# A change to a kernel

A Trainium2 kernel in Tile for eight cores. Each change is traced through the code before it is run; then its result is given, and at the end why.

## The inputs

From the reference program:

~~~python
D_MODEL = 1024
BATCH = 1
SEQ = 512
DEPTH = 2
CHUNK = 64
Q_BLOCK = 128
P_DIM = 256
MLA_HEADS = 8
MLA_NOPE = 64
MLA_ROPE = 32
MLA_V = 64
Q_LORA = 256
KV_LORA = 256
ROPE_BASE = 10000.0
SB_HEADS = 8
SB_DIM = 64
FOX_HEADS = 16
FOX_DIM = 64
D_FF = ((-(-8 * D_MODEL // 3)) + 255) // 256 * 256
DEEPNORM_ALPHA = (2.0 * DEPTH) ** 0.25
DEEPNORM_BETA = (8.0 * DEPTH) ** -0.25
N_EVEN = (DEPTH + 1) // 2
N_ODD = DEPTH // 2
IN_A = Q_LORA + KV_LORA + MLA_ROPE
IN_B = 3 * SB_HEADS * SB_DIM
IN_C = 3 * FOX_HEADS * FOX_DIM + FOX_HEADS
MIX_A = MLA_HEADS * MLA_V + SB_HEADS * SB_DIM
MIX_C = FOX_HEADS * FOX_DIM
kernel_name = "hybrid_mla_stickbreak_fox_deepnorm"
_drawn_inputs = setup_float32
def setup_float32(seed: int = 0) -> dict:
    key = jax.random.key(0)
    ks = iter(jax.random.split(key, 32))
    def dense(shape, fan_in, scale=1.0):
        return jax.random.normal(next(ks), shape, jnp.float32) * (fan_in ** -0.5) * scale
    def gain(shape):
        return 1.0 + 0.02 * jax.random.normal(next(ks), shape, jnp.float32)
    def bias(shape):
        return 0.02 * jax.random.normal(next(ks), shape, jnp.float32)
    return {
        "x": jax.random.normal(next(ks), (BATCH, SEQ, D_MODEL), jnp.float32),
        "p": jax.random.normal(next(ks), (DEPTH, BATCH, SEQ, P_DIM), jnp.float32),
        "a_w_in": dense((N_EVEN, D_MODEL, IN_A + IN_B), D_MODEL),
        "a_q_norm": gain((N_EVEN, Q_LORA)),
        "a_w_uq": dense((N_EVEN, Q_LORA, MLA_HEADS * (MLA_NOPE + MLA_ROPE)), Q_LORA),
        "a_kv_norm": gain((N_EVEN, KV_LORA)),
        "a_w_ukv": dense((N_EVEN, KV_LORA, MLA_HEADS * (MLA_NOPE + MLA_V)), KV_LORA),
        "a_w_out": dense((N_EVEN, MIX_A, D_MODEL), MIX_A, DEEPNORM_BETA),
        "c_w_in": dense((N_ODD, D_MODEL, IN_C), D_MODEL),
        "c_b_f": jax.random.uniform(next(ks), (N_ODD, FOX_HEADS), jnp.float32, 1.0, 4.0),
        "c_w_out": dense((N_ODD, MIX_C, D_MODEL), MIX_C, DEEPNORM_BETA),
        "ffn_w1": dense((DEPTH, D_MODEL, D_FF), D_MODEL),
        "ffn_w3": dense((DEPTH, D_MODEL, D_FF), D_MODEL),
        "ffn_w2": dense((DEPTH, D_FF, D_MODEL), D_FF, DEEPNORM_BETA),
        "ln1_g": gain((DEPTH, D_MODEL)),
        "ln1_b": bias((DEPTH, D_MODEL)),
        "ln2_g": gain((DEPTH, D_MODEL)),
        "ln2_b": bias((DEPTH, D_MODEL)),
        "ple_w_proj": dense((DEPTH, P_DIM, D_MODEL), P_DIM),
        "ple_w_gate": dense((DEPTH, D_MODEL, D_MODEL), D_MODEL),
        "ple_b_gate": bias((DEPTH, D_MODEL)),
    }
def setup_float32(seed=0):
    import zlib
    import numpy as np
    out = dict(_drawn_inputs(seed))
    spreads = {}
    factors = {'a_q_norm': 8.0, 'a_kv_norm': 8.0, 'ple_b_gate': 8.0}
    for name, (base, spread) in spreads.items():
        noise = np.random.default_rng([zlib.crc32(name.encode()), seed]).standard_normal(out[name].shape)
        drawn = base * np.exp(spread * noise) if base else spread * noise
        out[name] = __import__('jax').numpy.asarray(drawn.astype(out[name].dtype))
    for name, factor in factors.items():
        out[name] = (out[name] * factor).astype(out[name].dtype)
    return out
def setup_inputs():
    return {k: jnp.asarray(v).astype(jnp.bfloat16) for k, v in setup_float32(0).items()}
~~~

## The kernel

This version passes the check below. Parts that the changes do not touch are left out, as marked.

~~~python
import numpy as np
from concourse import mybir
import concourse.bass as bass
from concourse.kernels.custom_comms.mesh import tile_mesh_allgather_device, tile_mesh_alltoall_device
BF = mybir.dt.bfloat16
F32 = mybir.dt.float32
FP = mybir.dt.float16
AF = mybir.ActivationFunctionType
ALU = mybir.AluOpType
AX = mybir.AxisListType
SYNC = mybir.DependencyInfo(mybir.DependencyClass.Sync, mybir.DependencyReason.DATA)
RG = [list(range(8))]
ALL = ("core_a", "core_b", "hbm")
ALPHA = float(4.0 ** 0.25)
NEG = -1.0e30
def input_shard_spec():
    return {
        "a_w_uq": (None, None, ALL),
        "a_w_ukv": (None, None, ALL),
        "ffn_w1": (None, None, ALL),
        "ffn_w3": (None, None, ALL),
        "ffn_w2": (None, ALL, None),
    }
# ... lines 24 to 58 left out
    qrt = np.concatenate([c, c, s, s], axis=1).T
    return bfc, krt, np.ascontiguousarray(qrt).astype(np.float32)
BNAMES = ["ident", "negtri", "negones", "m_mla", "m_cau", "m_sbT", "m_01", "e4", "sel0", "sel1", "ah", "al", "tri", "gm", "misc"]
def kernel(tc, ins, outs):
    nc = tc.nc
    out = outs[0]
    pe, act, dve, pool = nc.tensor, nc.scalar, nc.vector, nc.gpsimd
    bfc, krt, qrt = _tables()
    import ml_dtypes
    d_id = nc.inline_tensor(np.ascontiguousarray(bfc[:, 0:128]).astype(ml_dtypes.bfloat16), name="c_id")
    d_bfc = nc.inline_tensor(np.ascontiguousarray(bfc[:, 128:]).astype(ml_dtypes.bfloat16), name="c_bf")
    d_krt = nc.inline_tensor(krt, name="c_krt")
    d_qrt = nc.inline_tensor(qrt, name="c_qrt")
    pid = nc.partition_id()
    with tc.sbuf_pool(name="sb", bufs=1) as sb, tc.psum_pool(name="ps", bufs=1) as ps:
        def T(shape, dt, name, tag=None, bufs=1):
            return sb.tile(shape, dt, name=name, tag=tag or name, bufs=bufs)
        EV = {}
        def PT(name, tag="S", shape=(128, 512), dt=F32):
            return ps.tile(list(shape), dt, name=name, tag=tag, bufs={"S": 3, "T": 2, "A": 3}[tag])
        def after(d, ev):
            if ev is not None:
                tc.add_manual_dep(d.ins, ev.ins.name, SYNC, reason="paced load")
        def ld(o, i, ev=None):
            d = nc.sync.dma_start(out=o, in_=i)
            after(d, ev)
            return d
        mk = T([1, 1], F32, "mk")
        def mark():
            return tc.keep_in_program_order(pool.memset(mk[:], 0.0))
        ci = T([128, 128], BF, "ci")
        cb = T([128, 128 * (len(BNAMES) - 1)], BF, "cb")
        C = {n: cb[:, (i - 1) * 128:i * 128] for i, n in enumerate(BNAMES)}
        C["ident"] = ci[:]
        idh = T([128, 128], FP, "idh")
        krs = T([64, 64], F32, "krs")
        qrs = T([128, 512], F32, "qrs")
        x_own = T([64, 1024], BF, "x_own")
# ... lines 97 to 100 left out
        wc = T([128, 8, 544], BF, "wc")
# ... lines 102 to 106 left out
        xoT = T([128, 8, 64], BF, "xoT")
        xsend = T([128, 2, 8, 32], BF, "xsend")
        xall0 = [T([128, 8, 8, 32], BF, "xin%d" % h, tag="xall%d" % h) for h in range(2)]
        tp = PT("tp_xo", "T", (128, 1024), BF)
        for k in range(8):
            pe.transpose(tp[:, k * 64:(k + 1) * 64], x_own[:, k * 128:(k + 1) * 128], C["ident"][0:64, 0:64])
        EV["xs"] = dve.tensor_copy(xsend[:].rearrange("p h k t -> p k h t"), tp[:, 0:512].rearrange("p (k h t) -> p k h t", k=8, h=2))
        dve.tensor_copy(xoT[:].rearrange("p k t -> p (k t)"), tp[:, 0:512])
        for h in range(2):
            tile_mesh_allgather_device(tc, xall0[h][:].rearrange("p r k t -> p r (k t)"), xsend[:, h].rearrange("p k t -> p (k t)"),
                                       "R p f -> S p R f", replica_groups=RG, stream="AB"[h])
        wsb = T([128, 8, 3, 64], BF, "wsb")
        for j in range(3):
            ld(wsb[:, :, j, :], ins["a_w_in"][0][:, bass.ds(pid * 64 + 544 + 512 * j, 64)].rearrange("(k p) n -> p k n", p=128), EV["xs"])
        ld(cb[:], d_bfc[:, :], EV["xs"])
        uq = T([128, 2, 96], BF, "uq")
        ukv = T([128, 2, 128], BF, "ukv")
        gq = T([128, 2, 2], BF, "gq")
        ld(gq[:, 0, :], ins["a_q_norm"][0].rearrange("(f p) -> p f", p=128), EV["xs"])
        ld(gq[:, 1, :], ins["a_kv_norm"][0].rearrange("(f p) -> p f", p=128), EV["xs"])
        ld(uq[:], ins["a_w_uq"][0].rearrange("(f p) n -> p f n", p=128), EV["xs"])
        ld(ukv[:], ins["a_w_ukv"][0].rearrange("(f p) n -> p f n", p=128), EV["xs"])
        wout, gate, proj, w1, w3, w2 = {}, {}, {}, {}, {}, {}
        vec4 = T([4, 5, 2, 256], BF, "vec4")
        p_own = T([128, 256], BF, "p_own")
# ... lines 132 to 134 left out
        nhalf = T([128, 1], F32, "nhalf")
# ... lines 136 to 146 left out
        def p_wout(l):
            wout[l] = t = T([128, 8, 1024], BF, "wout%d" % l, tag="wout")
            if l == 0:
                v = ins["a_w_out"][0].rearrange("(j r p) n -> j p r n", j=2, p=64)
                return [(t[j * 64:(j + 1) * 64, q * 4:q * 4 + 4, :], v[j][:, q * 4:q * 4 + 4, :]) for q in range(2) for j in range(2)]
            v = ins["c_w_out"][0].rearrange("(k p) n -> p k n", p=128)
            return [(t[:, q:q + 2, :], v[:, q:q + 2, :]) for q in range(0, 8, 2)]
        def p_big(dst, key, name, src, tag, nk=8, step=2):
# ... lines 155 to 157 left out
        def p_w13(l):
            r = []
            for d, n in ((w1, "w1"), (w3, "w3")):
                d[l] = t = T([128, 8, 352], BF, "%s_%d" % (n, l), tag=n)
                v = ins["ffn_" + n][l].rearrange("(k p) n -> p k n", p=128)
                r += [(t[:, q * 4:q * 4 + 4, :], v[:, q * 4:q * 4 + 4, :]) for q in range(2)]
            return r
# ... lines 165 to 168 left out
        def p_vec():
            return [(vec4[:, j, :, :], ins[n].rearrange("l (g f) -> g l f", g=4))
                    for j, n in enumerate(["ln1_g", "ln1_b", "ln2_g", "ln2_b", "ple_b_gate"])]
# ... lines 172 to 180 left out
        def fetch(ev, *lists):
            for l in lists:
                for o, i in l:
                    ld(o, i, ev)
        pool.tensor_copy(idh[:], C["ident"])
        pool.tensor_scalar(out=aid[:], in0=C["ident"], scalar1=ALPHA, scalar2=None, op0=ALU.mult)
        uqs = T([128, 2, 128], FP, "uqs")
        ukvs = T([128, 2, 128], FP, "ukvs")
        gqf = T([128, 2, 2], F32, "gqf")
        def prep_small():
            dve.tensor_copy(gqf[:], gq[:])
            for f in range(2):
                dve.tensor_scalar(out=uqs[:, f, 0:96], in0=uq[:, f, :], scalar1=gqf[:, 0, f:f + 1], scalar2=float(96.0 ** -0.5), op0=ALU.mult, op1=ALU.mult)
                dve.tensor_scalar(out=uqs[:, f, 96:112], in0=uqs[:, f, 80:96], scalar1=-1.0, scalar2=None, op0=ALU.mult)
                dve.tensor_copy(uqs[:, f, 112:128], uqs[:, f, 64:80])
                dve.tensor_scalar(out=ukvs[:, f, :], in0=ukv[:, f, :], scalar1=gqf[:, 1, f:f + 1], scalar2=None, op0=ALU.mult)
            dve.tensor_copy(tri[:], C["tri"])
            dve.tensor_copy(gmat[:], C["gm"])
            dve.tensor_copy(nmask[:], C["misc"][:, 0:1])
        cps = PT("cps", "A")
        for k in range(8):
            st, sp_ = (k == 0), (k == 7)
            pe.matmul(cps[0:64, 0:256], xoT[:, k, :], wc[:, k, 0:256], start=st, stop=sp_, skip_group_check=True)
            pe.matmul(cps[64:128, 0:256], xoT[:, k, :], wc[:, k, 256:512], start=st, stop=sp_, skip_group_check=True)
        kps_ = PT("krps", "A")
        for k in range(8):
            pe.matmul(kps_[0:64, 0:32], xoT[:, k, :], wc[:, k, 512:544], start=(k == 0), stop=(k == 7))
        junk = T([128, 256], BF, "junk", bufs=2)
        ss = T([128, 1], F32, "ss")
        act.activation(junk[:], cps[:, 0:256], AF.Square, scale=1.0 / 16, accum_out=ss[:])
        msq = T([128, 1], F32, "msq")
        dve.tensor_scalar(out=msq[:], in0=ss[:], scalar1=1e-6, scalar2=None, op0=ALU.add)
        rr = T([128, 1], F32, "rr")
        pool.tensor_tensor(out=rr[:], in0=msq[:], in1=nhalf[:], op=ALU.pow)
        krt_ = T([64, 128], FP, "krtile")
        pool.memset(krt_[:, 0:64], 0.0)
        ka = T([64, 32], F32, "ka")
        kb_ = T([64, 32], F32, "kb_")
        dve.tensor_tensor(out=ka[:], in0=kps_[0:64, 0:32], in1=krs[:, 0:32], op=ALU.mult)
        dve.tensor_tensor(out=kb_[:, 0:16], in0=kps_[0:64, 16:32], in1=krs[:, 32:48], op=ALU.mult)
        dve.tensor_tensor(out=kb_[:, 16:32], in0=kps_[0:64, 0:16], in1=krs[:, 48:64], op=ALU.mult)
        dve.tensor_tensor(out=krt_[:, 64:96], in0=ka[:], in1=kb_[:], op=ALU.add)
        dve.tensor_tensor(out=krt_[:, 96:128], in0=ka[:], in1=kb_[:], op=ALU.add)
        cn = T([128, 256], FP, "cn")
        dve.tensor_scalar(out=cn[:], in0=cps[:, 0:256], scalar1=rr[:, 0:1], scalar2=None, op0=ALU.mult)
        tp = PT("tp_c", "T", (128, 1024), FP)
        for f in range(2):
            pe.transpose(tp[:, f * 128:(f + 1) * 128], cn[:, f * 128:(f + 1) * 128], idh[:])
        pe.transpose(tp[:, 256:320], krt_[:], idh[0:64, 0:64])
        cT = T([128, 320], FP, "cT")
        ev_c = dve.tensor_copy(cT[:], tp[:, 0:320])
        cTa = T([128, 8, 320], FP, "cTa")
        tile_mesh_allgather_device(tc, cTa[:], cT[:], "R p f -> S p R f", replica_groups=RG, stream="A")
        EV["c"] = ev_c
        prep_small()
        qTs, kTs = T([64, 512], BF, "qTs"), T([64, 512], BF, "kTs")
        vs = T([128, 4, 64], BF, "vs")
        qTm, kTm = T([128, 512], FP, "qTm"), T([128, 512], FP, "kTm")
        vm = T([128, 4, 64], FP, "vm")
        qTf, kTf = T([128, 512], BF, "qTf"), T([128, 512], BF, "kTf")
        vf = T([128, 4, 128], BF, "vf")
        sp4 = T([128, 4, 4], F32, "sp4")
        spc = T([128, 3, 4], F32, "spc")
        a4 = T([4, 512], BF, "a4")
        sbsp = {}
        vb = T([128, 5, 2, 256], F32, "vb")
        def prep_vectors():
            for j in range(4):
                t = PT("vps%d" % j, "A")
                pe.matmul(t[:], C["e4"][0:4, :], vec4[:, j].rearrange("p l f -> p (l f)"), start=True, stop=True)
                (act.copy if j % 2 else dve.tensor_copy)(vb[:, j].rearrange("p l f -> p (l f)"), t[:])
        pT = T([128, 2, 128], BF, "pT")
        phalf = {}
        def prep_p():
            tp = PT("tp_p", "T", (128, 1024), BF)
            for f in range(2):
                pe.transpose(tp[:, f * 128:(f + 1) * 128], p_own[:, f * 128:(f + 1) * 128], C["ident"])
            dve.tensor_copy(pT[:].rearrange("p f t -> p (f t)"), tp[:, 0:256])
            for l in range(2):
                for h in range(2):
                    t = PT("pp%d%d" % (l, h), "A")
                    i = l * 2 + h
                    for f in range(2):
                        for g in range(4):
                            pe.matmul(t[g * 32:(g + 1) * 32, 0:256], pT[:, f, i * 32:(i + 1) * 32], proj[l][:, f, g * 256:(g + 1) * 256],
                                      start=(f == 0), stop=(f == 1), tile_position=(0, g * 32), skip_group_check=True)
                    d = T([128, 256], F32, "ph%d%d" % (l, h))
                    act.activation(d[:], t[:, 0:256], AF.Copy, scale=0.5)
                    phalf[l, h] = d
        def sb_qkv(h):
            hs = slice(h * 256, (h + 1) * 256)
            xa = xall0[h]
            qk = PT("sbqk", "S")
            for k in range(8):
                pe.matmul(qk[:, 0:256].rearrange("p (r t) -> p r t", r=8), wsb[:, k, 0:2, :].rearrange("p j n -> p (j n)"), xa[:, :, k, :], start=(k == 0), stop=(k == 7))
            act.activation(qTs[:, hs], qk[0:64, 0:256], AF.Copy, scale=0.125)
            dve.tensor_copy(kTs[:, hs], qk[64:128, 0:256])
            v = PT("sbv", "S")
            for b in range(2):
                for k in range(8):
                    for r in range(4):
                        pe.matmul(v[r * 32:(r + 1) * 32, b * 64:(b + 1) * 64], xa[:, b * 4 + r, k, :], wsb[:, k, 2, :],
                                  start=(k == 0 and b == 0), stop=(k == 7), tile_position=(0, r * 32), skip_group_check=True)
            dve.tensor_copy(vs[:, h * 2:h * 2 + 2, :].rearrange("p b n -> p (b n)"), v[:, 0:128])
        def sb_softplus(h):
            Z = {}
            nkb = h * 2 + 2
            for pr in range(nkb // 2):
                z = PT("sbz%d" % pr, "SA"[h])
                for j in range(2):
                    kb = pr * 2 + j
                    c0 = 128 if kb == h * 2 + 1 else 0
                    Z[kb] = (z, j * 256, c0)
                    pe.matmul(z[:, j * 256 + c0:(j + 1) * 256], kTs[:, kb * 128:(kb + 1) * 128], qTs[:, h * 256 + c0:(h + 1) * 256],
                              start=(j == 0), stop=False, skip_group_check=True)
            sp = T([128, nkb, 256], BF, "sbsp%d" % h)
            for kb in range(nkb):
                z, o, c0 = Z[kb]
                act.activation(sp[:, kb, c0:256], z[:, o + c0:o + 256], AF.Softplus)
                if kb >= h * 2:
                    dve.tensor_tensor(out=sp[:, kb, c0:c0 + 128], in0=sp[:, kb, c0:c0 + 128], in1=C["m_01"], op=ALU.mult)
            sbsp[h] = (sp, Z, nkb)
        def sb_exp(h):
            sp, Z, nkb = sbsp[h]
            A = T([128, nkb, 256], BF, "sba%d" % h)
            for kb in range(nkb - 1, -1, -1):
# ... lines 307 to 317 left out
                else:
                    act.activation(A[:, o:o + 2, :].rearrange("p k t -> p (k t)"), z[:, 0:512], AF.Exp)
            sbsp[h] = (A, Z, nkb)
        def sb_pv(h, O):
            A, Z, nkb = sbsp[h]
            for kb in range(nkb):
                c0 = Z[kb][2]
                pe.matmul(O[64:128, c0:256], vs[:, kb, :], A[:, kb, c0:256], start=(kb == 0), stop=(kb == nkb - 1), skip_group_check=True)
        def mla_qkv(h):
            hs = slice(h * 256, (h + 1) * 256)
            def cr(f, j):
                o = f * 128 + j * 64 + h * 32
                return cTa[:, :, o:o + 32]
            qp = PT("mq", "S")
            for f in range(2):
                pe.matmul(qp[:, 0:256].rearrange("p (r t) -> p r t", r=8), uqs[:, f, :], cr(f, 0), start=(f == 0), stop=(f == 1))
            act.copy(qTm[0:64, hs], qp[0:64, 0:256])
# ... lines 335 to 347 left out
        def softmax_block(h, b, q_ap, k_ap, mask, aug, v_of, O, o0, nm):
            Q = h * 2 + b
            n = (Q + 1) * 128
            S = PT("S" + nm, "S")
            pe.matmul(S[:, 0:n], q_ap, k_ap(n), start=True, stop=False, skip_group_check=True)
            if aug is not None:
                pe.matmul(S[:, 0:n], aug, a4[:, 0:n], start=False, stop=False, skip_group_check=True)
# ... lines 355 to 358 left out
            P = T([128, 512], dt_, "P", bufs=4)
            act.activation(P[:, 0:n], S[:, 0:n], AF.Exp, bias=st[:, 1:2], accum_out=st[:, 2:3])
            dve.reciprocal(st[:, 3:4], st[:, 2:3])
            dve.tensor_scalar(out=P[:, 0:n], in0=P[:, 0:n], scalar1=st[:, 3:4], scalar2=None, op0=ALU.mult)
            tp = PT("tp_P", "T", (128, 1024), dt_)
            for kb in range(Q + 1):
                pe.transpose(tp[:, kb * 128:(kb + 1) * 128], P[:, kb * 128:(kb + 1) * 128], id_)
            Pt = T([128, 512], dt_, "Pt", bufs=4)
            if b == 0:
                dve.tensor_copy(Pt[:, 0:n], tp[:, 0:n])
            else:
                act.copy(Pt[:, 0:n], tp[:, 0:n])
            for kb in range(Q + 1):
                pe.matmul(O[o0:o0 + 64, b * 128:(b + 1) * 128], v_of(kb), Pt[:, kb * 128:(kb + 1) * 128],
                          start=(kb == 0), stop=(kb == Q), skip_group_check=True)
        xw = {}
        def exch_o(h, l, O):
            s = T([128, 256], BF, "osend%d" % h)
            EV["o", h, l] = dve.tensor_copy(s[:], O[:, 0:256])
            r = T([128, 8, 32], BF, "orecv%d_%d" % (h, l))
            tile_mesh_alltoall_device(tc, r[:], s[:].rearrange("p (s t) -> p s t", s=8), replica_groups=RG, stream="AB"[h])
            return r
        def layer_norm(Y, l, which, h):
            st6 = T([128, 6], F32, "st6", bufs=2)
            dve.bn_stats(st6[:], Y[:, 0:256])
            st2 = T([128, 2], F32, "st2", bufs=2)
            dve.bn_aggr(st2[:], st6[:])
            dve.scalar_tensor_tensor(out=st2[:, 1:2], in0=st2[:, 0:1], scalar=st2[:, 0:1], in1=st2[:, 1:2], op0=ALU.mult, op1=ALU.add)
            pe.matmul(Y[:, 256:258], gmat[:], st2[:], start=False, stop=True, skip_group_check=True)
            ms = T([128, 4], F32, "ms", bufs=2)
            dve.tensor_copy(ms[:, 0:2], Y[:, 256:258])
            dve.scalar_tensor_tensor(out=ms[:, 2:3], in0=ms[:, 0:1], scalar=ms[:, 0:1], in1=ms[:, 1:2], op0=ALU.mult, op1=ALU.subtract, reverse1=True)
# ... lines 391 to 393 left out
            dve.scalar_tensor_tensor(out=t[:], in0=Y[:, 0:256], scalar=ms[:, 0:1], in1=vb[:, which * 2, l, :], op0=ALU.subtract, op1=ALU.mult)
            xb = T([128, 256], BF, "xb", bufs=2)
            dve.scalar_tensor_tensor(out=xb[:], in0=t[:], scalar=rs[:, 0:1], in1=vb[:, which * 2 + 1, l, :], op0=ALU.mult, op1=ALU.add)
            def full():
                x = T([128, 256], F32, "xres%d" % h, bufs=2)
                dve.scalar_tensor_tensor(out=x[:], in0=t[:], scalar=rs[:, 0:1], in1=vb[:, which * 2 + 1, l, :], op0=ALU.mult, op1=ALU.add)
                return x
            return xb, full
        def to_featmajor(xb, h, nm):
            tp = PT("tp_" + nm, "T", (128, 1024), BF)
            for c in range(2):
                pe.transpose(tp[:, c * 128:(c + 1) * 128], xb[:, c * 128:(c + 1) * 128], C["ident"])
            s = T([128, 2, 4, 32], BF, "fm%d" % h, bufs=2)
            EV["x", h] = dve.tensor_copy(s[:].rearrange("p c g t -> p (c g t)"), tp[:, 0:256])
            return s
        def gather_fm(s, h):
            r = T([128, 8, 2, 4, 32], BF, "xall%d" % h, bufs=1)
            tile_mesh_allgather_device(tc, r[:].rearrange("p r c g t -> p r (c g t)"), s[:].rearrange("p c g t -> p (c g t)"),
                                       "R p f -> S p R f", replica_groups=RG, stream="AB"[h])
            return r
        def out_proj(h, l, r, xres):
            Y = PT("Y", "A")
# ... lines 416 to 428 left out
        def ffn(h, l, xa):
            u = T([128, 3, 256], BF, "u%d" % h)
            for m in range(3):
                M = 128 if m < 2 else 96
                ab = PT("ab", "S")
                for j, w in enumerate((w1[l], w3[l])):
                    for kc in range(8):
                        g, c = kc // 2, kc % 2
# ... lines 437 to 442 left out
                dve.scalar_tensor_tensor(out=u[0:M, m, :], in0=v[0:M, :], scalar=0.5, in1=ab[0:M, 256:512], op0=ALU.mult, op1=ALU.mult)
            s = T([128, 8, 8, 32], BF, "fsend%d" % h)
            for bp in range(4):
                f2 = PT("f2", "S")
                for m in range(3):
                    M = 128 if m < 2 else 96
                    for j in range(2):
# ... lines 450 to 459 left out
            tile_mesh_alltoall_device(tc, r[:].rearrange("p r b t -> p r (b t)"), s[:].rearrange("p s b t -> p s (b t)"), replica_groups=RG, stream="AB"[h])
            return r
        def ffn_sum(h, r, xres):
            Y = PT("Y2", "A")
# ... lines 464 to 471 left out
        def ple(h, l, x2, fm):
# ... lines 473 to 481 left out
            dve.scalar_tensor_tensor(out=th[:], in0=th[:], scalar=1.0, in1=phalf[l, h][:], op0=ALU.add, op1=ALU.mult)
            xb = T([128, 256], BF, "xb", bufs=2)
            dve.tensor_tensor(out=xb[:], in0=th[:], in1=x2[:], op=ALU.add)
            def full():
                x3 = T([128, 256], F32, "xres%d" % h, bufs=2)
                dve.tensor_tensor(out=x3[:], in0=th[:], in1=x2[:], op=ALU.add)
                return x3
            return xb, full
        def fox_qkv(h, xa):
# ... lines 491 to 496 left out
                    pe.matmul(qk[:, j * 256:(j + 1) * 256].rearrange("p (r t) -> p r t", r=8), wfx[:, kc, j * 128:(j + 1) * 128], rh(kc), start=(kc == 0), stop=(kc == 7), skip_group_check=True)
            act.activation(qTf[:, hs], qk[:, 0:256], AF.Copy, scale=0.125)
            dve.tensor_copy(kTf[:, hs], qk[:, 256:512])
            v = PT("fv", "S")
            for b in range(2):
                pe.matmul(v[:, b * 130:b * 130 + 130], onesrow[:], bfb[:], start=True, stop=False, skip_group_check=True)
                for kc in range(8):
# ... lines 504 to 510 left out
            for b in range(2):
                Q = h * 2 + b
                if Q == 0:
                    dve.tensor_copy(spc[:, 0, :], sp4[:, 0, :])
                elif Q < 3:
                    dve.tensor_tensor(out=spc[:, Q, :], in0=spc[:, Q - 1, :], in1=sp4[:, Q, :], op=ALU.add)
            c4 = PT("c4", "A")
            for b in range(2):
                Q = h * 2 + b
                if Q:
                    pe.matmul(c4[0:4, b * 128:(b + 1) * 128], spc[:, Q - 1, :], ones32[:], start=(b == 0), stop=False, skip_group_check=True)
                pe.matmul(c4[0:4, b * 128:(b + 1) * 128], sp4[:, Q, :], tri[:], start=(Q == 0), stop=True, skip_group_check=True)
            hi = T([4, 256], BF, "hi4", bufs=2)
            dve.tensor_copy(hi[:], c4[0:4, 0:256])
            dve.scalar_tensor_tensor(out=a4[:, hs], in0=hi[:], scalar=nmask[0:4, :], in1=c4[0:4, 0:256], op0=ALU.mult, op1=ALU.add)
        def half_prog(h):
            sb_qkv(h)
            sb_softplus(h)
            yield
            sb_exp(h)
            mla_qkv(h)
            O = PT("O", "A")
            for b in range(2):
                Q = h * 2 + b
                softmax_block(h, b, qTm[:, Q * 128:(Q + 1) * 128], lambda n: kTm[:, 0:n], C["m_mla"], None, lambda kb: vm[:, kb, :], O, 0, "m")
            sb_pv(h, O)
            r = exch_o(h, 0, O)
            loads("o0", h)
            xres = None
            for l in range(2):
                yield
                Y = out_proj(h, l, r, xres)
                xb, full = layer_norm(Y, l, 0, h)
                xa = gather_fm(to_featmajor(xb, h, "x1"), h)
                x1 = full()
                loads("x1_%d" % l, h)
                yield
                fr = ffn(h, l, xa)
                loads("f%d" % l, h)
                yield
                Y = ffn_sum(h, fr, x1)
                xb, full = layer_norm(Y, l, 1, h)
                fm = to_featmajor(xb, h, "x2")
                x2 = full()
                xb, full = ple(h, l, x2, fm)
                if l == 0:
                    xa = gather_fm(to_featmajor(xb, h, "x3"), h)
                    xres = full()
                    loads("x3", h)
                    yield
                    fox_qkv(h, xa)
                    O = PT("O", "A")
                    for hd in range(2):
                        for b in range(2):
                            Q = h * 2 + b
                            softmax_block(h, b, qTf[hd * 64:(hd + 1) * 64, Q * 128:(Q + 1) * 128], lambda n, hd=hd: kTf[hd * 64:(hd + 1) * 64, 0:n],
                                          C["m_cau"], C["sel%d" % hd][0:4, :], lambda kb, hd=hd: vf[:, kb, hd * 64:(hd + 1) * 64], O, hd * 64, "f")
                    r = exch_o(h, 1, O)
                    loads("o1", h)
            fin = T([128, 8, 256], BF, "xall%d" % h, bufs=1)
            tile_mesh_allgather_device(tc, fin[:], xb[:], "R p f -> S p R f", replica_groups=RG, stream="AB"[h])
            for g in range(4):
                (nc.sync if g % 2 else act).dma_start(out=out[0, h * 256:(h + 1) * 256, g * 256:(g + 1) * 256].rearrange("(r t) f -> t r f", r=8), in_=fin[g * 32:(g + 1) * 32])
        pend = {}
        def loads(stage, h):
# ... lines 576 to 585 left out
                fetch(EV["x", 1], w[:2])
            elif key == ("f0", 0):
                fetch(EV["f", 0], pend["wout1"][2:])
                prep_p()
            elif key == ("f0", 1):
                w = pend["w13"] = p_w13(1)
                fetch(EV["f", 1], w[:2])
# ... lines 593 to 598 left out
                fetch(EV["o", 0, 1], pend["gate1"][:2])
            elif key == ("o1", 1):
                fetch(EV["o", 1, 1], pend["gate1"][2:])
        A_, B_ = half_prog(0), half_prog(1)
        def step(g):
            try:
                next(g)
                return True
            except StopIteration:
                return False
        fetch(EV["c"], [(qrs[64:128, :], d_qrt[:, :])], p_wout(0), p_vec(), p_w13(0))
        step(A_)
        step(B_)
        step(A_)
        prep_vectors()
        la = lb = True
        while la or lb:
            lb = step(B_)
            la = step(A_)
~~~

## The check

Each version is built for the chip and then run in the instruction-level simulator with its race detector on. The run must end, and the outputs must be finite and agree with the reference within bounds. A version can fail by a data race, a semaphore race, a deadlock, NaN or inf, wrong values, a read of memory that it has not written, or a refusal by the build. The simulator fills memory that was never written with NaN and refuses most reads of bytes that still belong to an earlier tile. Tile gives a tile its slot at its first write; tiles of one tag take their slots in the order in which the code first writes them, while other ready work may be reordered; a deadlock over slots is found when the kernel is built.

## Change 1, to the kernel above

~~~diff
--- before.py
+++ after.py
@@ -59,10 +59,56 @@
     qrt = np.concatenate([c, c, s, s], axis=1).T
     return bfc, krt, np.ascontiguousarray(qrt).astype(np.float32)
 BNAMES = ["ident", "negtri", "negones", "m_mla", "m_cau", "m_sbT", "m_01", "e4", "sel0", "sel1", "ah", "al", "tri", "gm", "misc"]
+class PEW:
+    def __init__(self, eng):
+        self.eng, self.t = eng, 0.0
+    def _cost(self, o, rhs, mul):
+        n = 1
+        for d in o.shape[1:]:
+            n *= d
+        c = max(n / 2400.0, 0.027) + 0.002
+        if rhs.dtype == F32:
+            c *= 4
+        self.t += c * mul
+    def matmul(self, o, l, r, **kw):
+        m = o.shape[0]
+        self._cost(o, r, m / 128.0 if m in (32, 64) else 1.0)
+        return self.eng.matmul(o, l, r, **kw)
+    def transpose(self, o, i, ident):
+        self._cost(o, i, 1.0)
+        return self.eng.transpose(o, i, ident)
+class Proc:
+    def __init__(self, gen, ready=0.0, parent=None, rank=0):
+        self.gen, self.ready, self.parent, self.kids, self.rank = gen, ready, parent, 0, rank
+def run_procs(pe, procs, idle):
+    live = list(procs)
+    while live:
+        p = min(live, key=lambda q: (max(q.ready, pe.t), q.ready, q.rank))
+        if p.ready > pe.t:
+            idle(p.ready - pe.t)
+            pe.t = max(pe.t, p.ready)
+        try:
+            y = next(p.gen)
+        except StopIteration:
+            live.remove(p)
+            if p.parent is not None:
+                p.parent.kids -= 1
+                p.parent.ready = max(p.parent.ready, pe.t)
+                if p.parent.kids == 0:
+                    live.append(p.parent)
+            continue
+        if isinstance(y, list):
+            live.remove(p)
+            p.kids, p.ready = len(y), pe.t
+            live.extend(Proc(g, pe.t, p, p.rank + j * 0.01) for j, g in enumerate(y))
+        elif isinstance(y, tuple):
+            p.ready = max(pe.t, y[1])
+        else:
+            p.ready = pe.t + y
 def kernel(tc, ins, outs):
     nc = tc.nc
     out = outs[0]
-    pe, act, dve, pool = nc.tensor, nc.scalar, nc.vector, nc.gpsimd
+    pe, act, dve, pool = PEW(nc.tensor), nc.scalar, nc.vector, nc.gpsimd
     bfc, krt, qrt = _tables()
     import ml_dtypes
     d_id = nc.inline_tensor(np.ascontiguousarray(bfc[:, 0:128]).astype(ml_dtypes.bfloat16), name="c_id")
@@ -75,7 +121,7 @@
             return sb.tile(shape, dt, name=name, tag=tag or name, bufs=bufs)
         EV = {}
         def PT(name, tag="S", shape=(128, 512), dt=F32):
-            return ps.tile(list(shape), dt, name=name, tag=tag, bufs={"S": 3, "T": 2, "A": 3}[tag])
+            return ps.tile(list(shape), dt, name=name, tag=tag, bufs={"S": 3, "T": 2, "A": 2, "D": 1}[tag])
         def after(d, ev):
             if ev is not None:
                 tc.add_manual_dep(d.ins, ev.ins.name, SYNC, reason="paced load")
@@ -83,9 +129,6 @@
             d = nc.sync.dma_start(out=o, in_=i)
             after(d, ev)
             return d
-        mk = T([1, 1], F32, "mk")
-        def mark():
-            return tc.keep_in_program_order(pool.memset(mk[:], 0.0))
         ci = T([128, 128], BF, "ci")
         cb = T([128, 128 * (len(BNAMES) - 1)], BF, "cb")
         C = {n: cb[:, (i - 1) * 128:i * 128] for i, n in enumerate(BNAMES)}
@@ -107,25 +150,6 @@
         xoT = T([128, 8, 64], BF, "xoT")
         xsend = T([128, 2, 8, 32], BF, "xsend")
         xall0 = [T([128, 8, 8, 32], BF, "xin%d" % h, tag="xall%d" % h) for h in range(2)]
-        tp = PT("tp_xo", "T", (128, 1024), BF)
-        for k in range(8):
-            pe.transpose(tp[:, k * 64:(k + 1) * 64], x_own[:, k * 128:(k + 1) * 128], C["ident"][0:64, 0:64])
-        EV["xs"] = dve.tensor_copy(xsend[:].rearrange("p h k t -> p k h t"), tp[:, 0:512].rearrange("p (k h t) -> p k h t", k=8, h=2))
-        dve.tensor_copy(xoT[:].rearrange("p k t -> p (k t)"), tp[:, 0:512])
-        for h in range(2):
-            tile_mesh_allgather_device(tc, xall0[h][:].rearrange("p r k t -> p r (k t)"), xsend[:, h].rearrange("p k t -> p (k t)"),
-                                       "R p f -> S p R f", replica_groups=RG, stream="AB"[h])
-        wsb = T([128, 8, 3, 64], BF, "wsb")
-        for j in range(3):
-            ld(wsb[:, :, j, :], ins["a_w_in"][0][:, bass.ds(pid * 64 + 544 + 512 * j, 64)].rearrange("(k p) n -> p k n", p=128), EV["xs"])
-        ld(cb[:], d_bfc[:, :], EV["xs"])
-        uq = T([128, 2, 96], BF, "uq")
-        ukv = T([128, 2, 128], BF, "ukv")
-        gq = T([128, 2, 2], BF, "gq")
-        ld(gq[:, 0, :], ins["a_q_norm"][0].rearrange("(f p) -> p f", p=128), EV["xs"])
-        ld(gq[:, 1, :], ins["a_kv_norm"][0].rearrange("(f p) -> p f", p=128), EV["xs"])
-        ld(uq[:], ins["a_w_uq"][0].rearrange("(f p) n -> p f n", p=128), EV["xs"])
-        ld(ukv[:], ins["a_w_ukv"][0].rearrange("(f p) n -> p f n", p=128), EV["xs"])
         wout, gate, proj, w1, w3, w2 = {}, {}, {}, {}, {}, {}
         vec4 = T([4, 5, 2, 256], BF, "vec4")
         p_own = T([128, 256], BF, "p_own")
@@ -197,42 +221,72 @@
             dve.tensor_copy(tri[:], C["tri"])
             dve.tensor_copy(gmat[:], C["gm"])
             dve.tensor_copy(nmask[:], C["misc"][:, 0:1])
-        cps = PT("cps", "A")
-        for k in range(8):
-            st, sp_ = (k == 0), (k == 7)
-            pe.matmul(cps[0:64, 0:256], xoT[:, k, :], wc[:, k, 0:256], start=st, stop=sp_, skip_group_check=True)
-            pe.matmul(cps[64:128, 0:256], xoT[:, k, :], wc[:, k, 256:512], start=st, stop=sp_, skip_group_check=True)
-        kps_ = PT("krps", "A")
-        for k in range(8):
-            pe.matmul(kps_[0:64, 0:32], xoT[:, k, :], wc[:, k, 512:544], start=(k == 0), stop=(k == 7))
-        junk = T([128, 256], BF, "junk", bufs=2)
-        ss = T([128, 1], F32, "ss")
-        act.activation(junk[:], cps[:, 0:256], AF.Square, scale=1.0 / 16, accum_out=ss[:])
-        msq = T([128, 1], F32, "msq")
-        dve.tensor_scalar(out=msq[:], in0=ss[:], scalar1=1e-6, scalar2=None, op0=ALU.add)
-        rr = T([128, 1], F32, "rr")
-        pool.tensor_tensor(out=rr[:], in0=msq[:], in1=nhalf[:], op=ALU.pow)
-        krt_ = T([64, 128], FP, "krtile")
-        pool.memset(krt_[:, 0:64], 0.0)
-        ka = T([64, 32], F32, "ka")
-        kb_ = T([64, 32], F32, "kb_")
-        dve.tensor_tensor(out=ka[:], in0=kps_[0:64, 0:32], in1=krs[:, 0:32], op=ALU.mult)
-        dve.tensor_tensor(out=kb_[:, 0:16], in0=kps_[0:64, 16:32], in1=krs[:, 32:48], op=ALU.mult)
-        dve.tensor_tensor(out=kb_[:, 16:32], in0=kps_[0:64, 0:16], in1=krs[:, 48:64], op=ALU.mult)
-        dve.tensor_tensor(out=krt_[:, 64:96], in0=ka[:], in1=kb_[:], op=ALU.add)
-        dve.tensor_tensor(out=krt_[:, 96:128], in0=ka[:], in1=kb_[:], op=ALU.add)
-        cn = T([128, 256], FP, "cn")
-        dve.tensor_scalar(out=cn[:], in0=cps[:, 0:256], scalar1=rr[:, 0:1], scalar2=None, op0=ALU.mult)
-        tp = PT("tp_c", "T", (128, 1024), FP)
-        for f in range(2):
-            pe.transpose(tp[:, f * 128:(f + 1) * 128], cn[:, f * 128:(f + 1) * 128], idh[:])
-        pe.transpose(tp[:, 256:320], krt_[:], idh[0:64, 0:64])
-        cT = T([128, 320], FP, "cT")
-        ev_c = dve.tensor_copy(cT[:], tp[:, 0:320])
+        EXG = {}
         cTa = T([128, 8, 320], FP, "cTa")
-        tile_mesh_allgather_device(tc, cTa[:], cT[:], "R p f -> S p R f", replica_groups=RG, stream="A")
-        EV["c"] = ev_c
-        prep_small()
+        wsb = T([128, 8, 3, 64], BF, "wsb")
+        uq = T([128, 2, 96], BF, "uq")
+        ukv = T([128, 2, 128], BF, "ukv")
+        gq = T([128, 2, 2], BF, "gq")
+        def proc_c():
+            yield ("at", 13.0)
+            tp = PT("tp_xo", "T", (128, 1024), BF)
+            for k in range(8):
+                pe.transpose(tp[:, k * 64:(k + 1) * 64], x_own[:, k * 128:(k + 1) * 128], C["ident"][0:64, 0:64])
+            EV["xs"] = dve.tensor_copy(xsend[:].rearrange("p h k t -> p k h t"), tp[:, 0:512].rearrange("p (k h t) -> p k h t", k=8, h=2))
+            dve.tensor_copy(xoT[:].rearrange("p k t -> p (k t)"), tp[:, 0:512])
+            for h in range(2):
+                tile_mesh_allgather_device(tc, xall0[h][:].rearrange("p r k t -> p r (k t)"), xsend[:, h].rearrange("p k t -> p (k t)"),
+                                           "R p f -> S p R f", replica_groups=RG, stream="AB"[h])
+            for j in range(3):
+                ld(wsb[:, :, j, :], ins["a_w_in"][0][:, bass.ds(pid * 64 + 544 + 512 * j, 64)].rearrange("(k p) n -> p k n", p=128), EV["xs"])
+            ld(cb[:], d_bfc[:, :], EV["xs"])
+            ld(gq[:, 0, :], ins["a_q_norm"][0].rearrange("(f p) -> p f", p=128), EV["xs"])
+            ld(gq[:, 1, :], ins["a_kv_norm"][0].rearrange("(f p) -> p f", p=128), EV["xs"])
+            ld(uq[:], ins["a_w_uq"][0].rearrange("(f p) n -> p f n", p=128), EV["xs"])
+            ld(ukv[:], ins["a_w_ukv"][0].rearrange("(f p) n -> p f n", p=128), EV["xs"])
+            yield ("at", 15.0)
+            cps = PT("cps", "A")
+            kps_ = PT("krps", "A")
+            for q in range(2):
+                for k in range(q * 4, q * 4 + 4):
+                    st, sp_ = (k == 0), (k == 7)
+                    pe.matmul(cps[0:64, 0:256], xoT[:, k, :], wc[:, k, 0:256], start=st, stop=sp_, skip_group_check=True)
+                    pe.matmul(cps[64:128, 0:256], xoT[:, k, :], wc[:, k, 256:512], start=st, stop=sp_, skip_group_check=True)
+                for k in range(q * 4, q * 4 + 4):
+                    pe.matmul(kps_[0:64, 0:32], xoT[:, k, :], wc[:, k, 512:544], start=(k == 0), stop=(k == 7))
+                if q == 0:
+                    yield ("at", 16.6)
+            junk = T([128, 256], BF, "junk", bufs=2)
+            ss = T([128, 1], F32, "ss")
+            act.activation(junk[:], cps[:, 0:256], AF.Square, scale=1.0 / 16, accum_out=ss[:])
+            msq = T([128, 1], F32, "msq")
+            dve.tensor_scalar(out=msq[:], in0=ss[:], scalar1=1e-6, scalar2=None, op0=ALU.add)
+            rr = T([128, 1], F32, "rr")
+            pool.tensor_tensor(out=rr[:], in0=msq[:], in1=nhalf[:], op=ALU.pow)
+            krt_ = T([64, 128], FP, "krtile")
+            pool.memset(krt_[:, 0:64], 0.0)
+            ka = T([64, 32], F32, "ka")
+            kb_ = T([64, 32], F32, "kb_")
+            dve.tensor_tensor(out=ka[:], in0=kps_[0:64, 0:32], in1=krs[:, 0:32], op=ALU.mult)
+            dve.tensor_tensor(out=kb_[:, 0:16], in0=kps_[0:64, 16:32], in1=krs[:, 32:48], op=ALU.mult)
+            dve.tensor_tensor(out=kb_[:, 16:32], in0=kps_[0:64, 0:16], in1=krs[:, 48:64], op=ALU.mult)
+            dve.tensor_tensor(out=krt_[:, 64:96], in0=ka[:], in1=kb_[:], op=ALU.add)
+            dve.tensor_tensor(out=krt_[:, 96:128], in0=ka[:], in1=kb_[:], op=ALU.add)
+            cn = T([128, 256], FP, "cn")
+            dve.tensor_scalar(out=cn[:], in0=cps[:, 0:256], scalar1=rr[:, 0:1], scalar2=None, op0=ALU.mult)
+            yield 2.5
+            tp = PT("tp_c", "T", (128, 1024), FP)
+            for f in range(2):
+                pe.transpose(tp[:, f * 128:(f + 1) * 128], cn[:, f * 128:(f + 1) * 128], idh[:])
+            pe.transpose(tp[:, 256:320], krt_[:], idh[0:64, 0:64])
+            cT = T([128, 320], FP, "cT")
+            ev_c = dve.tensor_copy(cT[:], tp[:, 0:320])
+            tile_mesh_allgather_device(tc, cTa[:], cT[:], "R p f -> S p R f", replica_groups=RG, stream="C")
+            EXG["c"] = pe.t + 4.8
+            prep_small()
+            fetch(ev_c, [(qrs[64:128, :], d_qrt[:, :])], p_wout(0), p_vec(), p_w13(0))
+            yield ("at", 30.0)
+            prep_vectors()
         qTs, kTs = T([64, 512], BF, "qTs"), T([64, 512], BF, "kTs")
         vs = T([128, 4, 64], BF, "vs")
         qTm, kTm = T([128, 512], FP, "qTm"), T([128, 512], FP, "kTm")
@@ -243,6 +297,7 @@
         spc = T([128, 3, 4], F32, "spc")
         a4 = T([4, 512], BF, "a4")
         sbsp = {}
+        infl = []
         vb = T([128, 5, 2, 256], F32, "vb")
         def prep_vectors():
             for j in range(4):
@@ -252,6 +307,7 @@
         pT = T([128, 2, 128], BF, "pT")
         phalf = {}
         def prep_p():
+            yield ("at", 56.0)
             tp = PT("tp_p", "T", (128, 1024), BF)
             for f in range(2):
                 pe.transpose(tp[:, f * 128:(f + 1) * 128], p_own[:, f * 128:(f + 1) * 128], C["ident"])
@@ -270,11 +326,13 @@
         def sb_qkv(h):
             hs = slice(h * 256, (h + 1) * 256)
             xa = xall0[h]
+            yield ("at", 20.5 if h == 0 else 22.0)
             qk = PT("sbqk", "S")
             for k in range(8):
                 pe.matmul(qk[:, 0:256].rearrange("p (r t) -> p r t", r=8), wsb[:, k, 0:2, :].rearrange("p j n -> p (j n)"), xa[:, :, k, :], start=(k == 0), stop=(k == 7))
             act.activation(qTs[:, hs], qk[0:64, 0:256], AF.Copy, scale=0.125)
             dve.tensor_copy(kTs[:, hs], qk[64:128, 0:256])
+            yield 0
             v = PT("sbv", "S")
             for b in range(2):
                 for k in range(8):
@@ -283,10 +341,11 @@
                                   start=(k == 0 and b == 0), stop=(k == 7), tile_position=(0, r * 32), skip_group_check=True)
             dve.tensor_copy(vs[:, h * 2:h * 2 + 2, :].rearrange("p b n -> p (b n)"), v[:, 0:128])
         def sb_softplus(h):
+            yield 0.5
             Z = {}
             nkb = h * 2 + 2
             for pr in range(nkb // 2):
-                z = PT("sbz%d" % pr, "SA"[h])
+                z = PT("sbz%d" % pr, "SSA"[h + pr])
                 for j in range(2):
                     kb = pr * 2 + j
                     c0 = 128 if kb == h * 2 + 1 else 0
@@ -300,6 +359,7 @@
                 if kb >= h * 2:
                     dve.tensor_tensor(out=sp[:, kb, c0:c0 + 128], in0=sp[:, kb, c0:c0 + 128], in1=C["m_01"], op=ALU.mult)
             sbsp[h] = (sp, Z, nkb)
+            yield (2.8 if h == 0 else 2.0)
         def sb_exp(h):
             sp, Z, nkb = sbsp[h]
             A = T([128, nkb, 256], BF, "sba%d" % h)
@@ -318,6 +378,7 @@
                 else:
                     act.activation(A[:, o:o + 2, :].rearrange("p k t -> p (k t)"), z[:, 0:512], AF.Exp)
             sbsp[h] = (A, Z, nkb)
+            yield 0
         def sb_pv(h, O):
             A, Z, nkb = sbsp[h]
             for kb in range(nkb):
@@ -328,6 +389,7 @@
             def cr(f, j):
                 o = f * 128 + j * 64 + h * 32
                 return cTa[:, :, o:o + 32]
+            yield ("at", EXG["c"])
             qp = PT("mq", "S")
             for f in range(2):
                 pe.matmul(qp[:, 0:256].rearrange("p (r t) -> p r t", r=8), uqs[:, f, :], cr(f, 0), start=(f == 0), stop=(f == 1))
@@ -348,6 +410,10 @@
         def softmax_block(h, b, q_ap, k_ap, mask, aug, v_of, O, o0, nm):
             Q = h * 2 + b
             n = (Q + 1) * 128
+            yield 0
+            while len(infl) >= 3:
+                yield 0.2
+            infl.append(1)
             S = PT("S" + nm, "S")
             pe.matmul(S[:, 0:n], q_ap, k_ap(n), start=True, stop=False, skip_group_check=True)
             if aug is not None:
@@ -360,6 +426,8 @@
             act.activation(P[:, 0:n], S[:, 0:n], AF.Exp, bias=st[:, 1:2], accum_out=st[:, 2:3])
             dve.reciprocal(st[:, 3:4], st[:, 2:3])
             dve.tensor_scalar(out=P[:, 0:n], in0=P[:, 0:n], scalar1=st[:, 3:4], scalar2=None, op0=ALU.mult)
+            yield 1.3 + n / 512.0 * 1.3
+            infl.pop()
             tp = PT("tp_P", "T", (128, 1024), dt_)
             for kb in range(Q + 1):
                 pe.transpose(tp[:, kb * 128:(kb + 1) * 128], P[:, kb * 128:(kb + 1) * 128], id_)
@@ -368,6 +436,7 @@
                 dve.tensor_copy(Pt[:, 0:n], tp[:, 0:n])
             else:
                 act.copy(Pt[:, 0:n], tp[:, 0:n])
+            yield 0.3 + n / 512.0 * 0.3
             for kb in range(Q + 1):
                 pe.matmul(O[o0:o0 + 64, b * 128:(b + 1) * 128], v_of(kb), Pt[:, kb * 128:(kb + 1) * 128],
                           start=(kb == 0), stop=(kb == Q), skip_group_check=True)
@@ -384,6 +453,7 @@
             st2 = T([128, 2], F32, "st2", bufs=2)
             dve.bn_aggr(st2[:], st6[:])
             dve.scalar_tensor_tensor(out=st2[:, 1:2], in0=st2[:, 0:1], scalar=st2[:, 0:1], in1=st2[:, 1:2], op0=ALU.mult, op1=ALU.add)
+            yield 1.1
             pe.matmul(Y[:, 256:258], gmat[:], st2[:], start=False, stop=True, skip_group_check=True)
             ms = T([128, 4], F32, "ms", bufs=2)
             dve.tensor_copy(ms[:, 0:2], Y[:, 256:258])
@@ -394,6 +464,7 @@
             dve.scalar_tensor_tensor(out=t[:], in0=Y[:, 0:256], scalar=ms[:, 0:1], in1=vb[:, which * 2, l, :], op0=ALU.subtract, op1=ALU.mult)
             xb = T([128, 256], BF, "xb", bufs=2)
             dve.scalar_tensor_tensor(out=xb[:], in0=t[:], scalar=rs[:, 0:1], in1=vb[:, which * 2 + 1, l, :], op0=ALU.mult, op1=ALU.add)
+            yield 1.9
             def full():
                 x = T([128, 256], F32, "xres%d" % h, bufs=2)
                 dve.scalar_tensor_tensor(out=x[:], in0=t[:], scalar=rs[:, 0:1], in1=vb[:, which * 2 + 1, l, :], op0=ALU.mult, op1=ALU.add)
@@ -430,6 +501,7 @@
             u = T([128, 3, 256], BF, "u%d" % h)
             for m in range(3):
                 M = 128 if m < 2 else 96
+                yield 0
                 ab = PT("ab", "S")
                 for j, w in enumerate((w1[l], w3[l])):
                     for kc in range(8):
@@ -443,6 +515,7 @@
                 dve.scalar_tensor_tensor(out=u[0:M, m, :], in0=v[0:M, :], scalar=0.5, in1=ab[0:M, 256:512], op0=ALU.mult, op1=ALU.mult)
             s = T([128, 8, 8, 32], BF, "fsend%d" % h)
             for bp in range(4):
+                yield (0.6 if bp == 0 else 0)
                 f2 = PT("f2", "S")
                 for m in range(3):
                     M = 128 if m < 2 else 96
@@ -482,6 +555,7 @@
             dve.scalar_tensor_tensor(out=th[:], in0=th[:], scalar=1.0, in1=phalf[l, h][:], op0=ALU.add, op1=ALU.mult)
             xb = T([128, 256], BF, "xb", bufs=2)
             dve.tensor_tensor(out=xb[:], in0=th[:], in1=x2[:], op=ALU.add)
+            yield 1.4
             def full():
                 x3 = T([128, 256], F32, "xres%d" % h, bufs=2)
                 dve.tensor_tensor(out=x3[:], in0=th[:], in1=x2[:], op=ALU.add)
@@ -497,6 +571,7 @@
                     pe.matmul(qk[:, j * 256:(j + 1) * 256].rearrange("p (r t) -> p r t", r=8), wfx[:, kc, j * 128:(j + 1) * 128], rh(kc), start=(kc == 0), stop=(kc == 7), skip_group_check=True)
             act.activation(qTf[:, hs], qk[:, 0:256], AF.Copy, scale=0.125)
             dve.tensor_copy(kTf[:, hs], qk[:, 256:512])
+            yield 0
             v = PT("fv", "S")
             for b in range(2):
                 pe.matmul(v[:, b * 130:b * 130 + 130], onesrow[:], bfb[:], start=True, stop=False, skip_group_check=True)
@@ -514,6 +589,7 @@
                     dve.tensor_copy(spc[:, 0, :], sp4[:, 0, :])
                 elif Q < 3:
                     dve.tensor_tensor(out=spc[:, Q, :], in0=spc[:, Q - 1, :], in1=sp4[:, Q, :], op=ALU.add)
+            yield 0.9
             c4 = PT("c4", "A")
             for b in range(2):
                 Q = h * 2 + b
@@ -523,50 +599,56 @@
             hi = T([4, 256], BF, "hi4", bufs=2)
             dve.tensor_copy(hi[:], c4[0:4, 0:256])
             dve.scalar_tensor_tensor(out=a4[:, hs], in0=hi[:], scalar=nmask[0:4, :], in1=c4[0:4, 0:256], op0=ALU.mult, op1=ALU.add)
+        def fox_block_gens(h, O):
+            r = []
+            for b in range(2):
+                for hd in range(2):
+                    Q = h * 2 + b
+                    r.append(softmax_block(h, b, qTf[hd * 64:(hd + 1) * 64, Q * 128:(Q + 1) * 128], lambda n, hd=hd: kTf[hd * 64:(hd + 1) * 64, 0:n],
+                                           C["m_cau"], C["sel%d" % hd][0:4, :], lambda kb, hd=hd: vf[:, kb, hd * 64:(hd + 1) * 64], O, hd * 64, "f"))
+            return r
         def half_prog(h):
-            sb_qkv(h)
-            sb_softplus(h)
-            yield
-            sb_exp(h)
-            mla_qkv(h)
+            yield from sb_qkv(h)
+            yield from sb_softplus(h)
+            yield from sb_exp(h)
+            yield from mla_qkv(h)
             O = PT("O", "A")
-            for b in range(2):
-                Q = h * 2 + b
-                softmax_block(h, b, qTm[:, Q * 128:(Q + 1) * 128], lambda n: kTm[:, 0:n], C["m_mla"], None, lambda kb: vm[:, kb, :], O, 0, "m")
+            yield 0.8
+            yield [softmax_block(h, b, qTm[:, (h * 2 + b) * 128:(h * 2 + b + 1) * 128], lambda n: kTm[:, 0:n], C["m_mla"], None,
+                                 lambda kb: vm[:, kb, :], O, 0, "m") for b in range(2)]
             sb_pv(h, O)
             r = exch_o(h, 0, O)
             loads("o0", h)
+            yield 3.6
             xres = None
             for l in range(2):
-                yield
                 Y = out_proj(h, l, r, xres)
-                xb, full = layer_norm(Y, l, 0, h)
+                xb, full = yield from layer_norm(Y, l, 0, h)
                 xa = gather_fm(to_featmajor(xb, h, "x1"), h)
                 x1 = full()
                 loads("x1_%d" % l, h)
-                yield
-                fr = ffn(h, l, xa)
+                yield 4.8
+                fr = yield from ffn(h, l, xa)
                 loads("f%d" % l, h)
-                yield
+                yield 4.8
                 Y = ffn_sum(h, fr, x1)
-                xb, full = layer_norm(Y, l, 1, h)
+                xb, full = yield from layer_norm(Y, l, 1, h)
                 fm = to_featmajor(xb, h, "x2")
                 x2 = full()
-                xb, full = ple(h, l, x2, fm)
+                yield 0.5
+                xb, full = yield from ple(h, l, x2, fm)
                 if l == 0:
                     xa = gather_fm(to_featmajor(xb, h, "x3"), h)
                     xres = full()
                     loads("x3", h)
-                    yield
-                    fox_qkv(h, xa)
+                    yield 4.8
+                    yield from fox_qkv(h, xa)
                     O = PT("O", "A")
-                    for hd in range(2):
-                        for b in range(2):
-                            Q = h * 2 + b
-                            softmax_block(h, b, qTf[hd * 64:(hd + 1) * 64, Q * 128:(Q + 1) * 128], lambda n, hd=hd: kTf[hd * 64:(hd + 1) * 64, 0:n],
-                                          C["m_cau"], C["sel%d" % hd][0:4, :], lambda kb, hd=hd: vf[:, kb, hd * 64:(hd + 1) * 64], O, hd * 64, "f")
+                    yield 0.9
+                    yield fox_block_gens(h, O)
                     r = exch_o(h, 1, O)
                     loads("o1", h)
+                    yield 3.6
             fin = T([128, 8, 256], BF, "xall%d" % h, bufs=1)
             tile_mesh_allgather_device(tc, fin[:], xb[:], "R p f -> S p R f", replica_groups=RG, stream="AB"[h])
             for g in range(4):
@@ -586,7 +668,6 @@
                 fetch(EV["x", 1], w[:2])
             elif key == ("f0", 0):
                 fetch(EV["f", 0], pend["wout1"][2:])
-                prep_p()
             elif key == ("f0", 1):
                 w = pend["w13"] = p_w13(1)
                 fetch(EV["f", 1], w[:2])
@@ -599,19 +680,11 @@
                 fetch(EV["o", 0, 1], pend["gate1"][:2])
             elif key == ("o1", 1):
                 fetch(EV["o", 1, 1], pend["gate1"][2:])
-        A_, B_ = half_prog(0), half_prog(1)
-        def step(g):
-            try:
-                next(g)
-                return True
-            except StopIteration:
-                return False
-        fetch(EV["c"], [(qrs[64:128, :], d_qrt[:, :])], p_wout(0), p_vec(), p_w13(0))
-        step(A_)
-        step(B_)
-        step(A_)
-        prep_vectors()
-        la = lb = True
-        while la or lb:
-            lb = step(B_)
-            la = step(A_)
+        dum = T([128, 512], BF, "dum")
+        pool.memset(dum[:], 0.0)
+        dps = PT("dps", "D")
+        def idle(t):
+            pass
+        pe.t = 9.0
+        with tc.manual_schedule(engines={mybir.EngineType.PE}):
+            run_procs(pe, [Proc(proc_c(), 0), Proc(half_prog(0), 0, None, 1), Proc(half_prog(1), 0, None, 2), Proc(prep_p(), 0, None, 3)], idle)
~~~

### Trace

1. The diff in order.
 - `PEW`, `Proc`, `run_procs` are added: a Python-time clock `t` and a picker of generators. `pe` becomes `PEW(nc.tensor)`.
 - `PT`: tag A goes from 3 to 2 buffers, and a tag D with 1 appears.
 - `mk`/`mark` are removed.
 - The `tp_xo`, gather, load, `cps`/`krps` and `cT` code moves into `proc_c`. The `cTa` gather moves to `stream="C"`.
 - `prep_p` becomes a process at 56.0.
 - `sb_qkv`, `sb_softplus`, `sb_exp`, `mla_qkv`, `softmax_block`, `layer_norm`, `ffn`, `ple` and `fox_qkv` get yields. `sbz` tags become `"SSA"[h + pr]`. `infl` is added.
 - `half_prog` uses `yield from` and lists of child generators; fox blocks go b-major.
 - `dum` and `dps` are added, and everything runs under `manual_schedule` for PE.

2. PSUM space. S 3 + T 2 + A 2 + D 1 = 8 tiles, each 2 KiB per partition (512 fp32, or 1024 two-byte elements). The Trainium skill's PSUM page gives 8 banks of 2 KiB, so this fits exactly. `dps` is never written, but its tag D still counts among the 8.

3. Can names be read before they exist? `proc_c` resumes at 13.0. It traces `xs`, both gathers, `wsb`, `cb`, `gq`, `uq` and `ukv` loads. It resumes at 15.0 and 16.6; one q costs 8 × 0.054 + 4 × 0.0145 = 0.49, so it ends near 17.1, and `yield 2.5` gives 19.6. Transposes cost 0.14, so `EXG["c"]` is about 24.5, set at 19.7. `sb_qkv(0)` begins at 20.5 and `sb_qkv(1)` at 22.0, so `xall0` and `wsb` have writers traced before their readers. `prep_small` is traced at 19.7, after the `cb` and `uq` loads. `mla_qkv` reads `EXG["c"]` only after about 25.8. No KeyError or unwritten read among the printed lines.

4. Can the fixed PE order meet two A slots already taken by tiles that only later PE work frees? Tiles of A in the printed lines: `cps`, `krps`, `vps`, `pp`, `sbz1` of half 1, `O`, `Y`, `Y2`, `c4`. `cps` and `krps` stay open across the 16.6 yield, but no other A tile is written before 20.5.
 - Half 0: qk 20.5 to 21.37, v to 21.83, softplus (0.16) starts at 22.87, and `yield 2.8` gives 25.8.
 - Half 1: qk 22.0 to 22.87, v to 23.5, softplus 24.0 to 24.4 (`sbz0` in S, `sbz1` in A), `sb_exp` ready 26.4. Its body is partly left out.
 - Within each half `sbz1`, `O`, `Y`, `Y2` and `c4` follow one another, so each half holds one A slot over its yields. Two halves make two.

5. Third users of A. `prep_vectors` comes at 30.0. Half 0 spawns its MLA blocks near 27.9. Block 0 has its transpose after 1.3 + 0.325, near 29.6, and PV 0.375 later, near 30.1. Half 1 spawns near 29.8; its first block has n = 384, so PV is at least 2.275 + 0.525 later, past 32.5. At 30.0 `O` of half 1 has no write and thus no slot. At most `O` of half 0 is held; four `vps` tiles rotate through the other slot, each freed by ACT or DVE. A microsecond of error in the left-out costs does not change that.

6. `prep_p` at 56.0. Half 0 reaches `Y` near 35.5, the x1 gather near 40, and `ffn` near 45. Half 1 follows about 2.5 later. One `ffn` m-step is 16 × 0.109 = 1.74, and two halves alternate, so 56 falls among `ab`/`f2` work, where only S is used. `Y2` needs another 4.8 after `ffn` ends, near 65. So the four `pp` tiles find A free. `ple` reads `phalf[l, h]` several microseconds later than prep_p. In the earlier order `prep_p` ran in ("f0", 0), after the fetch stages through ("x1_0", 1); here that stage comes near 42. The bodies that fetch `proj` and `p_own` are left out.

7. S slots. `sbz` of half 0 and `sbz0` of half 1 may both be open between 24.0 and 26. That leaves one S slot for any passing tile, and `sbv` of half 1 is freed by DVE. Once `sb_exp(0)` is issued two are left for `mq`. Score tiles `S` are freed by the ACT exp, not by a later PE instruction. `infl` also caps score blocks at 3, so no cycle.

8. SBUF tags held across PE yields. `P` has 4 buffers, held up to the transpose; `infl` permits 3 at once. `Pt` has 4, held for at most 0.6 plus queueing, while a replacement block needs at least 1.6 first, so a fifth does not arise. `xb`, `st2` and `ms` have 2, and each half holds at most one of each. `t` and `rs` are allocated in left-out lines.

9. Does splitting cause a zero-region fault? As the Trainium skill's PSUM page puts it, a starting matmul clears bits, not data, over bank × quadrants. PV loops hold no yield, so another block's start meets only finished groups in `O`; their data stays. `cps` rows 0:64 and 64:128 are separate quadrants. The `gmat` write at columns 256:258 lands after `yield 1.1`, but in its own bank; nothing else writes there between.

10. Does half 1 ever read half 0 data traced later? `kTs`, `kTm`, `vm`: half 0 is first by one segment or more. In `fox_qkv`, half 1 reads `spc[:, 1]`, written in half 0's v segment; ties go to the older `ready`, so half 0's v segment precedes half 1's. `a4[0:256]` is written after half 0's 0.9 yield; half 1 reaches its blocks after its own 0.9 + 0.9. Closed by the picker's key `(max(q.ready, pe.t), q.ready, q.rank)`.

11. Generator plumbing. `layer_norm`, `ffn` and `ple` return through `yield from`; `sb_pv`, `out_proj`, `ffn_sum` and `gather_fm` stay plain. A parent leaves `live`, and returns when `kids == 0`. The `infl` loop yields 0.2, so the clock advances. All ends.

12. `stream="C"`: the helper's handling of a third name is not printed, and the Trainium skill does not say. Its arguments are otherwise the former call's, and its input and output tiles are tracked. `dum` adds 1 KiB of SBUF, and its memset has no reader; the total cannot be formed.

13. Weighing: no fault was found on any printed path. The riskiest new access is a third A claimant under fixed PE order; the line `yield ("at", 30.0)` precedes half 1's first PV by over 2 us, and `("at", 56.0)` falls while both halves use S. Left over are stream C and the unseen bodies. The forecast is a pass.

Verdict before the run: it passes the check (chance of passing: 77 in 100).

### Result

The version passed the check.

## Why change 1 passed

A near version deadlocked:

~~~text
concourse.bass_interp.DeadlockException: Deadlock detected!
Tile P_1617 (needed by I-1618, InstActivation from kernel.py::422) is waiting for a slot of tag 'P' (without tag= or offset=, a tile's tag is its name) of pool 'sb' (bufs=4); all of that tag's slots are held by P_1577, P_1587, P_1597, P_1607.
Tile Sf_1641 (needed by I-1642, InstMatmult from kernel.py::76) is waiting for a slot of tag 'S' of pool 'ps' (bufs=3); all of that tag's slots are held by Sf_1611, Sf_1621, Sf_1631.
If the tiles on a line above must be live at the same time, raise bufs= for their tag or give some of them another tag.
[cut]
~~~

From that version to this one:

~~~diff
--- before.py
+++ after.py
@@ -298,4 +298,5 @@
         a4 = T([4, 512], BF, "a4")
         sbsp = {}
+        infl = []
         vb = T([128, 5, 2, 256], F32, "vb")
         def prep_vectors():
@@ -411,4 +412,7 @@
             n = (Q + 1) * 128
             yield 0
+            while len(infl) >= 3:
+                yield 0.2
+            infl.append(1)
             S = PT("S" + nm, "S")
             pe.matmul(S[:, 0:n], q_ap, k_ap(n), start=True, stop=False, skip_group_check=True)
@@ -424,4 +428,5 @@
             dve.tensor_scalar(out=P[:, 0:n], in0=P[:, 0:n], scalar1=st[:, 3:4], scalar2=None, op0=ALU.mult)
             yield 1.3 + n / 512.0 * 1.3
+            infl.pop()
             tp = PT("tp_P", "T", (128, 1024), dt_)
             for kb in range(Q + 1):
~~~

The place most easily broken is the fixed PE order in `softmax_block`. A block's score matmul takes an S slot, its exp takes a P slot, and only the block's later `pe.transpose` calls release that P slot. The exp is also what drains S. PE runs in the order `run_procs` issued, so a score that cannot get S blocks every transpose behind it.

The near version lacked the cap. Its message shows P_1577, P_1587, P_1597 and P_1607 filling all 4 P slots, with P_1617's activation waiting. Sf_1611, Sf_1621 and Sf_1631 fill all 3 S slots, with the matmul for Sf_1641 waiting. The numbers run ten apart from one block to the next, so this is seven fox blocks scored and an eighth blocking PE. Since PE keeps its issued order and the four P slots are still held, the transposes that would free P stand behind that eighth score. The two halves spawn four fox blocks each, so eight can be asked for.

`while len(infl) >= 3:` and `infl.append(1)` stand before the score. `infl.pop()` stands in the same segment as the transposes, with no yield between. At most 3 blocks therefore lie between score and transpose in PE order: 3 S slots and 3 of 4 P slots suffice, and PE never needs a fourth score before a transpose. The deciding rule, that a tile gets a slot of its tag at its first write, is stated under "The check"; the message reports the two waits that follow from it.

On a chip. No chip run of this version is shown, and a pass in the simulator leaves that open.

The trace in hindsight. The forecast was right. Step 8 decided it: P has 4 buffers, is held to the transpose, and `infl` permits 3. Step 7 is incomplete: S is drained by the exp, but that exp itself needs a P slot, which a later PE transpose frees; this is the chain in the near version's message. The last step then ranked tag A as the riskiest place and did not name the cap. Recounted costs agree, 0.49 for one q and 1.74 for an `ffn` m-step. The times near 27.9, 42, 45 and 65 rest on left-out bodies. The pass settles the doubt over `stream="C"` for the simulator only, and that over the unseen slot use by the build.

To carry over. When the order of PE work is fixed by hand, follow each tag's slot to the instruction that frees it, through any other tag that instruction needs, and count how many blocks can be started before the first freeing PE instruction is issued.
